# A change to a kernel

A Trainium2 kernel in raw Bass for eight cores. Each change is traced through the code before it is run; then its result is given, and at the end why.

## The inputs

From the reference program:

~~~python
D_MODEL = 4096
BATCH = 4
SEQ = 4096
DEPTH = 1
MIX_WIDTH = D_MODEL
HEAD_DIM = 128
A_WIDTH = MIX_WIDTH // 2
A_HEADS = A_WIDTH // HEAD_DIM
A_KEY_DIM = 128
A_KEY_WIDTH = A_HEADS * A_KEY_DIM
B_WIDTH = MIX_WIDTH - A_WIDTH
B_GROUP_DIM = 128
B_GROUPS = B_WIDTH // B_GROUP_DIM
GMLP_CHUNK = 128
GLA_CHUNK = 64
IN_COLS = 2 * A_KEY_WIDTH + 2 * A_WIDTH + 2 * B_WIDTH
D_FF = ((8 * D_MODEL + 3 * 256 - 1) // (3 * 256)) * 256
PLE_DIM = 256
EPS = 1e-6
kernel_name = "hymba_hgrn2_gmlp_hybrid"
def setup_inputs(seed: int = 0) -> dict:
    key = jax.random.key(seed)
    ks = jax.random.split(key, 20)
    nrm = jax.random.normal
    f32 = jnp.float32
    def gain(k, shape):
        return 1.0 + 0.01 * nrm(k, shape, f32)
    return {
        "x": nrm(ks[0], (BATCH, SEQ, D_MODEL), f32),
        "p": nrm(ks[1], (DEPTH, BATCH, SEQ, PLE_DIM), f32),
        "pre_mix_w": gain(ks[2], (DEPTH, D_MODEL)),
        "w_in": nrm(ks[3], (DEPTH, D_MODEL, IN_COLS), f32) * D_MODEL ** -0.5,
        "lb_param": nrm(ks[4], (DEPTH + 1, A_KEY_WIDTH), f32) * 0.5,
        "a_norm_w": gain(ks[5], (DEPTH, A_WIDTH)),
        "gmlp_ln_w": gain(ks[6], (DEPTH, B_WIDTH)),
        "gmlp_ln_b": 0.01 * nrm(ks[7], (DEPTH, B_WIDTH), f32),
        "w_spatial": nrm(ks[8], (DEPTH, B_GROUPS, GMLP_CHUNK, GMLP_CHUNK), f32) * GMLP_CHUNK ** -0.5,
        "b_spatial": gain(ks[9], (DEPTH, B_GROUPS, GMLP_CHUNK)),
        "w_out": nrm(ks[10], (DEPTH, MIX_WIDTH, D_MODEL), f32) * MIX_WIDTH ** -0.5,
        "post_mix_w": gain(ks[11], (DEPTH, D_MODEL)),
        "pre_ffn_w": gain(ks[12], (DEPTH, D_MODEL)),
        "w_gate": nrm(ks[13], (DEPTH, D_MODEL, D_FF), f32) * D_MODEL ** -0.5,
        "w_up": nrm(ks[14], (DEPTH, D_MODEL, D_FF), f32) * D_MODEL ** -0.5,
        "w_down": nrm(ks[15], (DEPTH, D_FF, D_MODEL), f32) * D_FF ** -0.5,
        "post_ffn_w": gain(ks[16], (DEPTH, D_MODEL)),
        "w_ple": nrm(ks[17], (DEPTH, PLE_DIM, D_MODEL), f32) * PLE_DIM ** -0.5,
        "w_ple_gate": nrm(ks[18], (DEPTH, D_MODEL, D_MODEL), f32) * D_MODEL ** -0.5,
        "post_ple_w": gain(ks[19], (DEPTH, D_MODEL)),
    }
~~~

## The kernel

This version passes the check below. Parts that the changes do not touch are left out, as marked.

~~~python
import numpy as np
import concourse.bass as bass
import concourse.mybir as mybir
from contextlib import ExitStack
from concourse.bass_utils import run_bass_kernel_spmd
F32, BF16 = mybir.dt.float32, mybir.dt.bfloat16
AF = mybir.ActivationFunctionType
ALU = mybir.AluOpType
AX = mybir.AxisListType
D = 4096
KC = 32
T = 1024
# ... lines 13 to 15 left out
NP = NJ // 2
NG = 2 * (NP - 2)
ND = KC // 2
NT = NG + 2 * ND
# ... lines 20 to 23 left out
SIGNALS = {
    "pe": {"setup": "cols resones wt rst bias", "rstd": "hones mones xones fones tones", "proj": "proj", "front": "vT kT",
           "score": "score", "update": "us", "out_a": "o oones", "value": "v", "gmlp": "u z", "mix_out": "out",
           "ramp": "ramp pramp", "mixer": "ga up", "product": "P", "down": "dn", "gate": "pg pl"},
# ... lines 28 to 37 left out
class Count:
    def __init__(self, nc, es, engine):
        self.of, self.n, self.at, self.dry = {}, {}, {}, True
        for name, things in SIGNALS[engine].items():
            sem = es.enter_context(nc.semaphore(f"{engine}_{name}"))
# ... lines 43 to 47 left out
    def inc(self, thing, *key):
        name, sem = self.of[thing]
        self.n[name] = self.n.get(name, 0) + 1
        self.at[(thing,) + key] = self.n[name]
        return sem, 1
    def when(self, thing, *key):
        return self.sem(thing), 0 if self.dry else self.at[(thing,) + key]
class Landings:
    def __init__(self, nc, es, name, n):
        self.sems = [es.enter_context(nc.semaphore(f"{name}_landed{i}")) for i in range(n)]
        self.i, self.at, self.dry = 0, {}, True
    def restart(self):
        self.i, self.dry = 0, False
    def inc(self, *key):
        n = len(self.sems)
        self.at[key] = (self.sems[self.i % n], 16 * (self.i // n + 1))
        self.i += 1
        return self.at[key][0], 16
    def when(self, *key):
        return (self.sems[0], 0) if self.dry else self.at[key]
class Dry:
    def then_inc(self, sem, n):
        return self
# ... lines 71 to 78 left out
    def wait_ge(self, sem, value):
        if self.seen.get(sem.name, 0) < value:
            self.e.wait_ge(sem, value)
            self.seen[sem.name] = value
class Ticks:
# ... lines 84 to 87 left out
    def tick(self, n=1):
        while n and self.todo:
            flow, i = self.todo[0]
            if i == flow.steps:
                self.todo.pop(0)
                continue
# ... lines 94 to 99 left out
def build(NB=2, NPB=2, chunks=CHUNKS):
# ... lines 101 to 108 left out
    w_out = din("w_out", [KC, 128, 4096])
    w_gate = din("w_gate", [NJ, 128, 4096])
    w_up = din("w_up", [NJ, 128, 4096])
    w_down = din("w_down", [KC, 128, NJ * 128])
    w_pg = din("w_pg", [KC, 128, 34 * 128])
    vecs_a = din("vecs_a", [112, 128])
    vecs_b = din("vecs_b", [128, 128])
    lnb_row = din("lnb_row", [1, 2048])
    b_sp = din("b_spatial", [1, 2048])
    w_sp = din("w_spatial", [16, 128, 128])
    y = nc.dram_tensor("y", [NB, 2, KC, 128, 512], F32, kind="ExternalOutput").ap()
    def scratch(name, shape, dt=F32):
        return nc.dram_tensor(name, shape, dt).ap()
    mixd = scratch("mixd", [2, KC, 128, 512])
    x1d = scratch("x1d", [2, KC, 128, 512])
    actd = scratch("actd", [NP, 128, 2048], BF16)
    accd = scratch("accd", [2, KC, 128, 512])
    ffd = scratch("ffd", [2, KC, 128, 512])
    td = scratch("td", [2, KC, 128, 512])
    x2d = scratch("x2d", [2, KC, 128, 512])
    rsd = scratch("rsd", [1, 2048])
    wmtd = scratch("wmtd", [128, 2048], BF16)
    biasd = scratch("biasd", [128, 2048])
    sd = scratch("sd", [128, 2048])
    with ExitStack() as es:
        def sb(name, shape, dt):
            return es.enter_context(nc.sbuf_tensor(name, shape, dt))
        ra_sb = sb("ra", [128, 64 * 512], BF16)
        rb_sb = sb("rb", [128, 64 * 512], BF16)
        wk_sb = sb("wk", [128, 77 * 512], BF16)
        cols = sb("cols", [128, 240], F32)
        lbc = sb("lbc", [128, 16], F32)
        oml = sb("oml", [128, 16], F32)
        ident = sb("ident", [128, 128], BF16)
        onesf = sb("onesf", [128, 128], F32)
        mask64 = sb("mask64", [64, 64], F32)
# ... lines 145 to 151 stand in the diff
            big, o = (ra_sb, 0) if u < 64 else (rb_sb, 64) if u < W0 else (wk_sb, W0)
            ap = big[:, (u - o) * 512:(u - o + n) * 512]
            return ap.bitcast(F32) if dt is F32 else ap
        def W(i):
            return W0 + i
        def R(i):
            return 64 * i
        def F(u):
            return uv(u, 2, F32)
        def slab(r, kc, half):
            return uv(R(r) + kc * 2 + half, 1)
        def pbf(i):
            return psum[i][:].bitcast(BF16)
        Sv = uv(W(69), 8, F32).rearrange("p (h v) -> p h v", v=128)
        identf = uv(W(62), 1, F32)[:, 0:128]
        MA, MB, XA, XB = (F(W(u)) for u in (61, 63, 65, 67))
        MACC, XACC = (MA, MB), (XA, XB)
        AC = [F(W(u)) for u in (44, 46, 73, 75)]
        EV = [F(W(u)) for u in (48, 50, 52, 54, 56, 58, 69, 71, 73, 75)]
        EP = [F(W(u)) for u in (45, 47, 49, 51, 53, 55, 57, 59, 73, 75)]
        anw = cols[:, 96:112]
        def wmix(k):
            return cols[:, k:k + 1]
        def wffn(k):
            return cols[:, 32 + k:33 + k]
        def wpmix(k):
            return cols[:, 112 + k:113 + k]
        def wpffn(k):
            return cols[:, 144 + k:145 + k]
        def wpple(k):
            return cols[:, 176 + k:177 + k]
        def stage(g):
            return 0 if g < NG else 1 + (g - NG) // ND
        def pair(g):
            return (g - NG) % ND
        def plain(g):
            return g >= NG and pair(g) == 0
# ... lines 189 to 191 left out
        def plan(stage, key, ap, u0, nu, nk, ncols):
            wat[stage + key] = len(wseq)
# ... lines 194 to 204 left out
        for bk in range(NB):
# ... lines 206 to 230 left out
            for g in range(NG):
# ... lines 232 to 234 left out
            for g in range(NG, NT):
                j0, nj = chunks[stage(g) - 1]
# ... lines 237 to 253 left out
        def operands(s, bk):
            rh, rc = (NPB + bk) % 2, 1 - (NPB + bk) % 2
            if s == 0:
                return quarters(rc), [sixteen(rh, i) for i in (1, 2, 3, 0)]
            if s == 1:
                return ([sixteen(*a) for a in ((rh, 3), (rh, 1), (rh, 2), (rc, 2))],
                        [sixteen(*a) for a in ((rc, 3), (rc, 0), (rh, 0), (rc, 1))])
            return ([sixteen(*a) for a in ((rh, 1), (rc, 0), (rh, 0), (rh, 2))],
                    [sixteen(*a) for a in ((rc, 3), (rc, 2), (rh, 3), (rc, 1))])
        def weight_sums(g, bk):
            if (g if stage(g) == 0 else g + 1) % 2 == 0:
                return [uv(W(16 + 4 * i), 4).rearrange("p (a n) -> p a n", n=512) for i in range(3)]
            return [operands(stage(g), bk)[0][1][:, 4 * i:4 * i + 4, :] for i in range(3)]
# ... lines 267 to 272 left out
        def wview(i):
            _, u0, nu, nk, ncols = wseq[i]
# ... lines 275 to 312 left out
        for bk in range(NB):
# ... lines 314 to 316 left out
        class Norm1:
# ... lines 318 to 325 left out
            def load(self, q, i):
                half, ps, kc = self.seq[i]
                j = i - len(self.bufs)
                if j >= 0:
                    _, pj, kj = self.seq[j]
                    if pj:
                        q.wait_ge(*dve.when("h", self.s, j))
                    elif kj:
# ... lines 334 to 337 left out
            def sync(self, q, i):
                nb = len(self.bufs)
                if i == 0:
                    self.gates[0](q)
                    for j in range(nb - 1):
                        self.load(q, j)
                i = self.at[i][0]
                if i is not None and i + nb - 1 < len(self.seq):
                    self.load(q, i + nb - 1)
            def scalar(self, q, i):
# ... lines 348 to 359 left out
                elif kc == 0:
# ... lines 361 to 375 left out
            def vector(self, q, i):
# ... lines 377 to 386 left out
                elif ps:
# ... lines 388 to 393 left out
        class Setup:
# ... lines 395 to 399 left out
            def sync(self, q, i):
# ... lines 401 to 406 left out
                elif i == 6:
# ... lines 408 to 414 left out
                elif i == 11:
# ... lines 416 to 424 left out
            def tensor(self, q, i):
# ... lines 426 to 433 left out
                elif i == 5:
# ... lines 435 to 437 left out
                elif 7 <= i <= 10:
# ... lines 439 to 447 left out
            def vector(self, q, i):
# ... lines 449 to 452 left out
                elif 1 <= i <= 4:
                    q.wait_ge(*pe.when("wt", i - 1))
                    q.e.tensor_copy(self.wmt[:, (i - 1) * 512:i * 512], psum[4][:]).then_inc(*dve.inc("wmt", i - 1))
                elif i == 5:
                    q.wait_ge(*pe.when("rst"))
                    q.e.tensor_copy(self.rsc[0:16, 128:256], psum[4][0:16, 0:128]).then_inc(*dve.inc("rsr"))
                elif 7 <= i <= 10:
# ... lines 460 to 462 left out
        class Last:
# ... lines 464 to 467 left out
            def load(self, q, k):
# ... lines 469 to 479 left out
            def sync(self, q, i):
                k = i // 2
                if i == 0:
                    self.sync_gate(q)
                    for j in range(len(self.sets)):
                        self.load(q, j)
                if i % 2:
# ... lines 487 to 489 left out
                    if k + len(self.sets) < KC:
                        self.load(q, k + len(self.sets))
# ... lines 492 to 510 left out
        class Sum1:
# ... lines 512 to 515 left out
            def load(self, q, i):
# ... lines 517 to 522 left out
            def sync(self, q, i):
# ... lines 524 to 529 left out
                if i < len(HALVES):
                    self.load(q, i)
# ... lines 532 to 542 left out
        class Sum2:
# ... lines 544 to 549 left out
            def load(self, q, i):
# ... lines 551 to 560 left out
            def sync(self, q, i):
                n = (i - 1) // 2
                if i == 0:
# ... lines 564 to 568 left out
                    self.load(q, 0)
                    self.load(q, 1)
                elif i % 2:
# ... lines 572 to 575 left out
                elif n + 2 < len(HALVES):
                    self.load(q, n + 2)
# ... lines 578 to 591 left out
        class FinA:
# ... lines 593 to 595 left out
            def load(self, q, k):
# ... lines 597 to 600 left out
            def sync(self, q, i):
                if i == 0:
# ... lines 603 to 609 left out
                    for k in range(5):
                        self.load(q, k)
                else:
# ... lines 613 to 615 left out
                    if k + 5 < KC:
                        self.load(q, k + 5)
# ... lines 618 to 722 left out
        for bk in range(NB - 1):
# ... lines 724 to 730 left out
        def tensor_program(e):
            q = Waits(e)
            bg = Ticks(lambda f, i: f.tensor(q, i))
            def use(*key):
                i = wat[key]
                q.wait_ge(*wl.when(i))
# ... lines 737 to 828 left out
            for bk in range(NB):
# ... lines 830 to 981 left out
                for half in range(2):
                    rb = [take() for _ in first]
# ... lines 984 to 993 left out
                for _, i in first:
# ... lines 995 to 1008 left out
                def product(g, i):
# ... lines 1010 to 1012 left out
                    (b11, b12, b21, b22), (t1, t2, t3, t4) = operands(stage(g), bk)
                    X, Q, Y = psum[g % 2][:], psum[2 + g % 2][:], psum[4 + g % 2][:]
                    if i == 1:
                        if g > 1:
                            q.wait_ge(*dve.when("c", bk, g - 2, 12))
                        out, tok, new = X, b11, True
                    elif i == 7:
# ... lines 1020 to 1022 left out
                        q.wait_ge(*dve.when("T3", bk, stage(g)))
                        out, tok, new = Q, t3, True
                    elif i == 6:
                        q.wait_ge(*act.when("r", bk, g, 1))
                        q.wait_ge(*dve.when("S2", bk, g))
                        q.wait_ge(*dve.when("T2", bk, stage(g)))
                        out, tok, new = X, t2, False
                    elif i == 2:
                        if g > 1:
                            q.wait_ge(*dve.when("c", bk, g - 2, 11))
                        out, tok, new = Y, b21, True
                    elif i == 5:
                        q.wait_ge(*act.when("r", bk, g, 2))
                        q.wait_ge(*dve.when("T1", bk, stage(g)))
                        out, tok, new = X, t1, False
                    elif i == 3:
                        q.wait_ge(*act.when("r", bk, g, 3))
                        q.wait_ge(*dve.when("S4", bk, g))
                        out, tok, new = X, b22, False
                    else:
                        q.wait_ge(*dve.when("c", bk, g, 22))
                        q.wait_ge(*dve.when("T4", bk, stage(g)))
                        out, tok, new = Q, t4, False
                    for k in range(16):
                        if i in (1, 2):
                            w = raw0[:, k + (16 if i == 2 else 0), :]
                        elif i in (7, 4):
                            w = raw1[:, k + (16 if i == 4 else 0), :]
                        else:
                            w = chunk_of({6: s2, 5: s1, 3: s4}[i], k)
                        ins = e.matmul(out, w, tok[:, k, :], start=(new and k == 0), stop=(k == 15), skip_group_check=True)
                    ins.then_inc(*pe.inc("P", bk, g, i))
                    done_with(i0, "P", bk, g, 2)
                    done_with(i1, "P", bk, g, 4)
                def eight(g):
                    raws = [use("mm", bk, "raw", g, v) for v in range(2)]
                    b11, b12, b21, b22 = operands(stage(g), bk)[0]
                    for c, b, lo, hi, seen in ((11, 4 + g % 2, b11, b21, 11), (21, 2 + g % 2, b11, b21, 21),
                                               (12, g % 2, b12, b22, 12), (22, 6, b12, b22, 22)):
                        view, i = raws[c // 10 - 1]
                        if c < 22:
# ... lines 1064 to 1070 stand in the diff
                        done_with(i, "P", bk, g, c)
                product(0, 1)
                for g in range(NT):
                    if plain(g):
                        eight(g)
                        product(g + 1, 1)
                        continue
                    for i in ORDER:
                        if i > 1:
                            product(g, i)
                        elif g + 1 < NT and not plain(g + 1):
                            product(g + 1, 1)
                banks = [6, 7, 4, 5, 0, 1, 2, 3]
                freed[6] = [(dve, "c", bk, NG + ND, 22)]
                for g in (NT - 2, NT - 1):
                    freed[g % 2] = [(dve, "c", bk, g, 12)]
                    freed[2 + g % 2] = [(dve, "c", bk, g, 21)]
                    freed[4 + g % 2] = [(dve, "c", bk, g, 11)]
                j0, nj = chunks[2]
                for d in range(KC):
                    view, i = use("mm", bk, "dn", d)
                    for half in range(2):
                        b = take()
                        bank_of["dn", bk, 2, d, half] = b
                        for k in range(nj):
                            if half and d == KC - 1 and k == nj // 2:
                                stat(MA, "f", 0, (dve, "fsum", bk, 0, KC - 1))
                            if d == 0 and half == 0 and k % 2 == 0:
                                q.wait_ge(*ld.when("act", bk, 3, k // 2))
                            ins = e.matmul(psum[b][:], view[:, k, :], uv(act_unit(bk, k // 2) + 2 * half + k % 2, 1),
                                           start=(k == 0), stop=(k == nj - 1))
                        ins.then_inc(*pe.inc("dn", bk, 2, d, half))
                        give(b, dve, "dn", bk, 2, d, half)
                    done_with(i, "dn", bk, 2, d, 1)
                pT = uv(W(69), 4).rearrange("p (k t) -> p k t", t=1024)
                first = [use("pg", bk, "pg", d) for d in range(RG)]
                def per_layer(view, d, half):
                    b = take()
                    bank_of["pl", bk, d, half] = b
                    q.wait_ge(*wl.when("p", bk))
# ... lines 1111 to 1115 left out
                for half in range(2):
                    rb = [take() for _ in first]
# ... lines 1118 to 1162 left out
        def scalar_program(e):
# ... lines 1164 to 1169 left out
            for half in range(2):
                for k in range(KC):
# ... lines 1172 to 1176 left out
                    else:
                        if k > 3:
                            q.wait_ge(*dve.when("ressum", half, k - 3))
                        elif half:
# ... lines 1181 to 1242 left out
            for bk in range(NB):
# ... lines 1244 to 1274 left out
                for g in range(16):
                    for half in range(2):
# ... lines 1277 to 1279 left out
                        elif bk == 0:
# ... lines 1281 to 1294 left out
                def state(H, c):
# ... lines 1296 to 1300 left out
                    elif H.half:
                        q.wait_ge(*dve.when("S", bk, H.u - 1, 7))
                    elif bk == 0:
# ... lines 1304 to 1357 left out
                        q.wait_ge(*pe.when("out", bk, KC - 1, half))
                    e.activation(slab(rc, k, half), xb, AF.Copy, scale=wffn(k)).then_inc(*act.inc("h2", bk, half, k))
                    e.activation(XACC[half] if k == 0 else mb, xb, AF.Square).then_inc(*act.inc("xsq", bk, half, k))
                for k in range(KC):
                    norm2(0, k)
                    if k == 4:
                        rstd(MB, "m", 1)
                rstd(XA, "x", 0)
                norm2(1, 0)
                norm2(1, 1)
                def first_silu(half):
                    for j in range(RJ):
                        q.wait_ge(*dve.when("rampr", bk, half, 2 * j))
                        e.activation(EV[2 * j], EV[2 * j], AF.Silu).then_inc(*act.inc("rsilu", bk, half, j))
                first_silu(0)
                for k in range(2, KC):
                    norm2(1, k)
                rstd(XB, "x", 1)
                first_silu(1)
                for half in range(2):
                    q.wait_ge(*dve.when("ga", bk, RJ, half))
                    e.activation(EV[2 * half], EV[2 * half], AF.Silu).then_inc(*act.inc("silu", bk, "one", half))
                def partial(g, n, i):
                    q.wait_ge(*pe.when("P", bk, g, i))
                    if g > NG + 1:
                        q.wait_ge(*sto.when("acc", bk, stage(g - 2), *tile_of(g - 2, {1: 11, 2: 21, 3: 22}[n])))
                    elif g > 1:
                        q.wait_ge(*dve.when("a", bk, g // 2 + 1, {1: 11, 2: 21, 3: 22}[n]))
                    else:
                        q.wait_ge(*dve.when("a", bk, "one", 1))
                    if g == 1 and n == 3:
                        q.wait_ge(*sto.when("act", bk, 1))
                    e.activation(EV[4 * (g % 2) + n - 1], psum[g % 2][:], AF.Copy).then_inc(*act.inc("r", bk, g, n))
                def silu(g, quarter, n):
                    if g % 2 == 0 and g < NG:
                        t = EV[n]
# ... lines 1394 to 1404 stand in the diff
                        partial(g + 1, 1, 1)
                    silu(g, 22, 2)
                    silu(g, 12, 3)
                    silu(g, 21, 1)
                for c in (22, 12):
                    q.wait_ge(*sto.when("acc", bk, 2, *tile_of(NT - 1, c)))
                q.wait_ge(*dve.when("cs", bk, NT - 1, 21))
                for i in range(2 * KC):
                    d, half = i // 2, i % 2
                    if i == 2 * KC - 1:
                        rstd(MA, "f", 0)
                    o = F(R(rc) + 2 * d) if half == 0 else EV[i % 6]
                    q.wait_ge(*dve.when("dn", bk, 2, d, half))
                    if i > 5:
                        q.wait_ge(*dve.when("fsum", bk, i % 2, (i - 4) // 2))
                    if d == 0:
                        q.wait_ge(*dve.when("x1", bk, 2 * KC - 1))
                    e.activation(MACC[half] if d == 0 else EV[6 + i % 4], o, AF.Square).then_inc(
                        *act.inc("fsq", bk, half, d))
                rstd(MB, "f", 1)
                n = 0
                def summed(d, half):
                    return dve.when("gsum", bk, d, half) if d else act.when("tsq", bk, half, 0)
                def sigmoid(d, half, pool_):
                    nonlocal n
                    e1, e2 = pool_[n % len(pool_)], pool_[(n + 1) % len(pool_)]
                    n += 2
                    q.wait_ge(*pe.when("pg" if d >= RG else "pramp", *((bk, d, half) if d >= RG else (bk, half))))
                    if (bk, d, half) in reuse:
                        pd, ph = reuse[bk, d, half]
                        q.wait_ge(*sto.when("t", bk, ph, pd))
                        q.wait_ge(*summed(pd, ph))
                    e.activation(e1, psum[bank_of["pg", bk, d, half]][:], AF.Sigmoid).then_inc(*act.inc("sig", bk, d, half))
                    return e1, e2
                def squares_of(d, half, e1, e2):
                    q.wait_ge(*dve.when("gate", bk, d, half))
# ... lines 1441 to 1488 left out
        def vector_program(e):
# ... lines 1490 to 1592 left out
            for bk in range(NB):
# ... lines 1594 to 1653 left out
                    e.tensor_tensor(H.rs, psum[4][:], H.rs, ALU.mult).then_inc(*dve.inc("on", *key))
# ... lines 1655 to 1683 left out
                for j in range(KC):
                    for half in range(2):
# ... lines 1686 to 1695 left out
                        elif half and j == 0:
# ... lines 1697 to 1738 left out
                def weight_sum(g):
# ... lines 1740 to 1745 left out
                    elif g == 1:
                        q.wait_ge(*pe.when("up", bk, RJ, 1))
                    else:
                        q.wait_ge(*pe.when("P", bk, g - 2, 22 if plain(g - 2) else 4))
                    q.wait_ge(*wl.when(i1))
                    e.tensor_tensor(s1, a21, a22, ALU.add).then_inc(*dve.inc("S1", bk, g))
                    q.wait_ge(*wl.when(i0))
# ... lines 1753 to 1757 left out
                (b11, b12, b21, b22), (t1, t2, t3, t4) = operands(0, bk)
                q.wait_ge(*act.when("h2", bk, 1, KC - 1))
                q.wait_ge(*act.when("h2", bk, 0, KC - 1))
                e.tensor_tensor(t1, b12, b11, ALU.subtract).then_inc(*dve.inc("T1", bk, 0))
                q.wait_ge(*pool.when("xsum", bk, 1, KC - 1))
                e.tensor_tensor(t3, b22, b12, ALU.subtract).then_inc(*dve.inc("T3", bk, 0))
                q.wait_ge(*dve.when("T1", bk, 0))
                e.tensor_tensor(t2, b22, t1, ALU.subtract).then_inc(*dve.inc("T2", bk, 0))
# ... lines 1766 to 1784 left out
                e.tensor_tensor(t4, b21, t2, ALU.subtract).then_inc(*dve.inc("T4", bk, 0))
                bg.add(sum1[bk])
                def quarter(g, c, tile, acc, half):
# ... lines 1788 to 1797 left out
                    else:
                        q.wait_ge(*act.when("r", bk, g, tile + 1))
                        e.tensor_tensor(t, ps, t, ALU.add).then_inc(*dve.inc("c", *key))
                        q.wait_ge(*dve.when("c", *key))
                        e.tensor_tensor(t, t, XACC[half], ALU.mult).then_inc(*dve.inc("cs", *key))
                    if g % 2:
                        p = g // 2 + 2
                        if c == 11:
                            q.wait_ge(*sto.when("act", bk, p - 1))
                            if p == 2:
                                q.wait_ge(*sto.when("act", bk, 0))
                        q.wait_ge(*act.when("silu", bk, g - 1, c))
                        q.wait_ge(*dve.when("c" if c == 12 else "cs", *key))
                        e.tensor_tensor(staged(p, c // 10 - 1, half), EV[tile], t, ALU.mult).then_inc(*dve.inc("a", bk, p, c))
                def down_quarter(g, c, tile, acc):
                    key, t, ps = (bk, g, c), EV[4 * (g % 2) + tile], psum[acc][:]
                    if c == 12 or plain(g):
                        if g > NG + 1:
                            q.wait_ge(*sto.when("acc", bk, stage(g - 2), *tile_of(g - 2, c)))
                        else:
                            q.wait_ge(*dve.when("a", bk, NP - 1, c))
                        if stage(g) == 1:
                            e.tensor_copy(t, ps).then_inc(*dve.inc("c", *key))
                        else:
                            q.wait_ge(*ld.when("acc", bk, g, c))
                            e.tensor_tensor(t, ps, AC[tile], ALU.add).then_inc(*dve.inc("c", *key))
                    else:
                        q.wait_ge(*act.when("r", bk, g, tile + 1))
                        e.tensor_tensor(t, ps, t, ALU.add).then_inc(*dve.inc("c", *key))
                        if stage(g) == 2:
                            q.wait_ge(*ld.when("acc", bk, g, c))
                            q.wait_ge(*dve.when("c", *key))
                            e.tensor_tensor(t, t, AC[tile], ALU.add).then_inc(*dve.inc("cs", *key))
                for g in range(NT):
                    if plain(g):
                        weight_sum(g + 1)
                        (b11, b12, b21, b22), (t1, t2, t3, t4) = operands(stage(g), bk)
# ... lines 1835 to 1841 stand in the diff
                        e.tensor_tensor(t2, b22, t1, ALU.subtract).then_inc(*dve.inc("T2", bk, stage(g)))
                        q.wait_ge(*dve.when("T2", bk, stage(g)))
                        e.tensor_tensor(t4, b21, t2, ALU.subtract).then_inc(*dve.inc("T4", bk, stage(g)))
                        for c, tile, b in ((11, 0, 4 + g % 2), (21, 1, 2 + g % 2), (12, 3, g % 2), (22, 2, 6)):
                            q.wait_ge(*pe.when("P", bk, g, c))
                            down_quarter(g, c, tile, b)
                        continue
                    for c, i, tile, b in ((11, 2, 0, 4 + g % 2), (22, 5, 2, 2 + g % 2), (12, 3, 3, g % 2), (21, 4, 1, 2 + g % 2)):
                        q.wait_ge(*pe.when("P", bk, g, i))
                        if stage(g):
                            down_quarter(g, c, tile, b)
                        else:
                            quarter(g, c, tile, b, c % 10 - 1)
                        if c == 22:
                            if g + 1 < NT and not plain(g + 1):
                                weight_sum(g + 1)
                            bg.tick(1)
                    if g == NG - 1:
                        bg.all()
                for c in (11, 22, 12, 21):
                    q.wait_ge(*sto.when("acc", bk, 2, *tile_of(NT - 1, c)))
                stg = EV[0:6]
                for i in range(2 * KC):
                    d, half = i // 2, i % 2
                    t = stg[i % 6]
                    if i == 2 * KC - 1:
                        add_up(0)
                    q.wait_ge(*pe.when("dn", bk, 2, d, half))
                    q.wait_ge(*ld.when("accf", bk, i))
                    o = F(R(rc) + 2 * d) if half == 0 else t
                    e.tensor_tensor(o, psum[bank_of["dn", bk, 2, d, half]][:], t, ALU.add).then_inc(
                        *dve.inc("dn", bk, 2, d, half))
                    if d:
                        todo.append((MACC[half], EV[6 + i % 4], "fsum", "fsq", (bk, half, d - 1) if d > 1 else None,
                                     (bk, half, d)))
                    add_up(2)
                add_up(0)
# ... lines 1879 to 1946 left out
        def pool_program(e):
# ... lines 1948 to 1961 left out
            def load(i):
# ... lines 1963 to 1965 left out
                e.dma_start(out=uv(u0, nu)[:, 0:nk * ncols], in_=ap).then_inc(*wl.inc(i))
            q.wait_ge(*dve.when("ressum", 0, KC - 1))
            for s in range(NPB):
                for n, i in enumerate(stage_w["pre", s]):
                    load(i)
                    if s == 0 and n == 3:
                        setup.gpsimd(q, 0)
            for bk in range(NB):
                rh = (NPB + bk) % 2
                rc = 1 - rh
                for n, i in enumerate(stage_w["vu", bk]):
                    if n == 4 and bk == 0:
                        q.wait_ge(*dve.when("S", "p", NPB * 32 - 1, 3))
                    load(i)
                for i in stage_w["hd", bk]:
                    load(i)
                ring = stage_w["mm", bk]
                raw0 = KC + 2 * RJ + 2
                for n, i in enumerate(ring):
                    if raw0 + 4 <= n < raw0 + 2 * NT and not plain((n - raw0) // 2 - 2):
# ... lines 1986 to 1988 left out
                    elif n == raw0 + 2 * NT:
                        q.wait_ge(*dve.when("S4", bk, NT - 2))
                    elif n == raw0 + 2 * NT + 1:
                        q.wait_ge(*pe.when("P", bk, NT - 1, 4))
                        q.wait_ge(*dve.when("S4", bk, NT - 1))
                    elif n == raw0 + 2 * NT + 3:
                        q.wait_ge(*dve.when("cs", bk, NT - 1, 21))
                    load(i)
# ... lines 1997 to 2005 left out
                for n, i in enumerate(ring[:RG]):
                    if n == RG - 1:
                        q.wait_ge(*pe.when("dn", bk, len(chunks) - 1, KC - 1, 1))
                    load(i)
# ... lines 2010 to 2012 left out
                e.dma_start(out=uv(W(69), 4), in_=pin[bk]).then_inc(*wl.inc("p", bk))
# ... lines 2014 to 2020 left out
                for i in ring[RG:]:
                    load(i)
        def sync_program(e):
# ... lines 2024 to 2039 left out
            for bk in range(NB):
# ... lines 2041 to 2080 left out
                        q.wait_ge(*dve.when("out", bk, j, half))
                        e.dma_start(out=mixd[half, j], in_=o).then_inc(*sto.inc("mix", bk, half, j))
                def x_load(half, k):
                    xb, mb = (EV[k % 8], None) if half == 0 else (
                        F(R(rh) + 32 + 4 * (k % 8)), F(R(rh) + 34 + 4 * (k % 8)))
                    if half == 0:
                        if k > 7:
                            q.wait_ge(*act.when("xsq", bk, 0, k - 8))
                            q.wait_ge(*act.when("h2", bk, 0, k - 8))
                        elif k == 0:
                            q.wait_ge(*dve.when("msum", bk, 0, KC - 1))
                            q.wait_ge(*dve.when("msum", bk, 1, KC - 1))
                            for j in range(KC - 5, KC):
                                q.wait_ge(*sto.when("mix", bk, 1, j))
                    else:
                        if k > 7:
                            q.wait_ge(*act.when("xsq", bk, 1, k - 8))
                            if k > 8:
                                q.wait_ge(*pool.when("xsum", bk, 1, k - 8))
                        else:
                            q.wait_ge(*pool.when("xsum", bk, 0, 17 + 2 * k))
                    e.dma_start(out=xb, in_=x[bk, half, k]).then_inc(*ld.inc("nx", bk, half, k))
                    if half:
                        q.wait_ge(*sto.when("mix", bk, 1, k))
                        e.dma_start(out=mb, in_=mixd[1, k]).then_inc(*ld.inc("nm", bk, k))
                for half in range(2):
                    for k in range(7):
                        x_load(half, k)
                    for k in range(7, KC):
                        x_load(half, k)
                bg.add(sum1[bk])
                def act_store(p):
                    if p < 2:
                        q.wait_ge(*dve.when("ramp", bk, 1, 1))
                    if p:
                        for c in (11, 12, 21, 22) if p > 1 else ():
                            q.wait_ge(*dve.when("a", bk, p, c))
# ... lines 2118 to 2130 stand in the diff
                def acc_load(g, c, tile):
                    d, half = tile_of(g, c)
                    if g == NG + ND:
                        q.wait_ge(*sto.when("x1", bk, 1, KC - 1))
                        q.wait_ge(*sto.when("act", bk, NP - 1))
                    q.wait_ge(*sto.when("acc", bk, 1, d, half))
                    e.dma_start(out=AC[tile], in_=accd[half, d]).then_inc(*ld.inc("acc", bk, g, c))
                def acc_store(g, c, tile):
                    d, half = tile_of(g, c)
                    q.wait_ge(*dve.when("cs" if stage(g) == 2 and c != 12 and not plain(g) else "c", bk, g, c))
                    e.dma_start(out=accd[half, d], in_=EV[4 * (g % 2) + tile]).then_inc(*sto.inc("acc", bk, stage(g), d, half))
                act_store(0)
                act_store(1)
                for g in range(NT):
# ... lines 2145 to 2160 stand in the diff
                            last_act_load(p)
                    if g < NG:
                        if g % 2:
                            act_store(g // 2 + 2)
                        continue
                    tiles = ((11, 0), (21, 1), (12, 3), (22, 2)) if plain(g) else ((11, 0), (22, 2), (12, 3), (21, 1))
                    if g == NG + ND:
                        for c, tile in tiles:
                            acc_load(g, c, tile)
                    for c, tile in tiles:
                        acc_store(g, c, tile)
                        if stage(g) == 2 and g + 1 < NT:
                            acc_load(g + 1, c, tile)
                stg = EV[0:6]
                def last_acc_load(i):
                    d, half = i // 2, i % 2
                    if i == 0:
                        for c in (11, 22, 12, 21):
                            q.wait_ge(*sto.when("acc", bk, 2, *tile_of(NT - 2, c)))
                    elif i in (4, 5):
                        q.wait_ge(*sto.when("acc", bk, 2, *tile_of(NT - 1, 11 if i == 4 else 21)))
                    elif i > 5:
                        dp, hp = (i - 6) // 2, i % 2
                        if hp:
                            q.wait_ge(*sto.when("ff", bk, 1, dp))
                            q.wait_ge(*act.when("fsq", bk, 1, dp))
                        else:
                            q.wait_ge(*dve.when("dn", bk, 2, dp, 0))
                    q.wait_ge(*sto.when("acc", bk, 2, d, half))
                    e.dma_start(out=stg[i % 6], in_=accd[half, d]).then_inc(*ld.inc("accf", bk, i))
                for i in range(4):
                    last_acc_load(i)
                for i in range(2 * KC):
                    d, half = i // 2, i % 2
                    q.wait_ge(*dve.when("dn", bk, 2, d, half))
                    e.dma_start(out=ffd[half, d], in_=F(R(rc) + 2 * d) if half == 0 else stg[i % 6]).then_inc(
# ... lines 2197 to 2199 left out
                def q_load(half, k):
# ... lines 2201 to 2212 left out
                    elif half and k > 7:
                        q.wait_ge(*pool.when("qh", bk, 1, k - 8))
                    elif half:
# ... lines 2216 to 2245 left out
                n = 0
                for d in range(RG, nd):
                    for half in range(2):
                        t_store(d, half, pool_)
                        bg.tick(3 if last else 5)
                bg.all()
                if last:
                    pool_ = EP[6:10]
                    n = 0
                    for half in range(2):
                        for d in range(nd, KC):
                            t_store(d, half, pool_)
                            if half:
                                bg.tick(8)
                        if half == 0:
                            bg.add(fin_a)
                    bg.all()
                    def y_load(k):
                        x2, t = F(R(rh) + 4 * (k % 16)), F(R(rh) + 4 * (k % 16) + 2)
                        if k == 0:
                            q.wait_ge(*pe.when("pg", bk, KC - 1, 1))
                        if k > 15:
                            q.wait_ge(*sto.when("y", bk, 1, k - 16))
                        q.wait_ge(*sto.when("x2", bk, k))
                        e.dma_start(out=x2, in_=x2d[1, k]).then_inc(*ld.inc("fx", bk, k))
                        q.wait_ge(*sto.when("t", bk, 1, k))
                        e.dma_start(out=t, in_=td[1, k]).then_inc(*ld.inc("ft", bk, k))
                    for k in range(16):
                        y_load(k)
                    for k in range(KC):
                        q.wait_ge(*dve.when("fa", bk, 1, k))
                        e.dma_start(out=y[bk, 1, k], in_=F(R(rh) + 4 * (k % 16))).then_inc(*sto.inc("y", bk, 1, k))
                        if k + 16 < KC:
                            y_load(k + 16)
            for b in range(NB):
                for half in range(2):
# ... lines 2282 to 2288 stand in the diff
            count.restart()
        @block.tensor
        def _(e):
            tensor_program(e)
        @block.vector
        def _(e):
            vector_program(e)
        @block.scalar
        def _(e):
            scalar_program(e)
        @block.gpsimd
        def _(e):
            pool_program(e)
        @block.sync
        def _(e):
            sync_program(e)
    return nc
def blocks_t(a):
    n = a.shape[0] // T
    return np.ascontiguousarray(a.reshape(n, 2, 512, KC, 128).transpose(0, 1, 3, 4, 2))
def col_blocks(w):
    k, n = w.shape
    return np.ascontiguousarray(w.reshape(k // 128, 128, n // 128, 128).transpose(2, 1, 0, 3)).reshape(n // 128, 128, k)
def make_in_maps(inputs, NB, NPB, ncores, seq):
    g = lambda k: np.ascontiguousarray(np.asarray(inputs[k], dtype=np.float32))
    x = g("x")
    p = g("p")[0]
    w_in = g("w_in")[0]
    vecs_a = np.concatenate([g("pre_mix_w")[0].reshape(32, 128), g("pre_ffn_w")[0].reshape(32, 128),
                             g("lb_param").reshape(32, 128), g("a_norm_w")[0].reshape(16, 128)], 0)
    vecs_b = np.concatenate([g("post_mix_w")[0].reshape(32, 128), g("post_ffn_w")[0].reshape(32, 128),
                             g("post_ple_w")[0].reshape(32, 128), g("gmlp_ln_w")[0].reshape(16, 128),
                             g("gmlp_ln_b")[0].reshape(16, 128)], 0)
    w_v = w_in[:, 10240:].reshape(4, 8, 128, 4, 512).transpose(3, 0, 2, 1, 4)
    shared = {
        "w_in": col_blocks(w_in[:, :10240]), "w_v": np.ascontiguousarray(w_v).reshape(16, 128, 4096),
# ... lines 2325 to 2331 left out
    NT = NB * T
    nhalf = seq // NT
    for c in range(ncores):
        b, hf = divmod(c, nhalf)
        m = dict(shared)
        m["x"] = blocks_t(x[b, hf * NT:(hf + 1) * NT])
        m["p"] = np.ascontiguousarray(p[b, hf * NT:(hf + 1) * NT].reshape(NB, T, 2, 128).transpose(0, 3, 2, 1)
# ... lines 2339 to 2341 left out
        else:
            m["xp"] = blocks_t(x[b, hf * NT - NPB * T:hf * NT])
        maps.append(m)
    return maps
def kernel(**inputs):
    NB, NPB = 2, 2
# ... lines 2348 to 2356 left out
~~~

## The check

Each version is built for the chip and then run in the instruction-level simulator with its race detector on. The run must end, and the outputs must be finite and agree with the reference within bounds. A version can fail by a data race, a semaphore race, a deadlock, NaN or inf, wrong values, a read of memory that it has not written, or a refusal by the build. The simulator fills memory that was never written with NaN and refuses most reads of bytes that still belong to an earlier tile.

## Change 1, to the kernel above

~~~diff
--- before.py
+++ after.py
@@ -145,7 +145,7 @@
         st = sb("st", [128, 112], F32)
         psum = [es.enter_context(nc.psum_tensor(f"ps{i}", [128, 512], F32)) for i in range(8)]
         pe, dve, act, pool = (Count(nc, es, n) for n in ("pe", "dve", "act", "pool"))
-        wl, ld, sto = (Landings(nc, es, n, k) for n, k in (("w", 8), ("load", 40), ("store", 40)))
+        wl, ld, sto, qua = (Landings(nc, es, n, k) for n, k in (("w", 8), ("load", 36), ("store", 40), ("quarter", 4)))
         block = es.enter_context(nc.Block())
         W0 = 128
         def uv(u, n, dt=BF16):
@@ -1064,7 +1064,7 @@
                             q.wait_ge(*dve.when("c", bk, g - 2, seen))
                         for k in range(KC):
                             if k % 16 == 0:
-                                q.wait_ge(*ld.when("act", bk, stage(g), k // 16, c % 10 - 1))
+                                q.wait_ge(*qua.when(bk, stage(g), k // 16, c % 10 - 1))
                             ins = e.matmul(psum[b][:], view[:, k, :], (lo if k < 16 else hi)[:, k % 16, :], start=(k == 0),
                                            stop=(k == KC - 1))
                         ins.then_inc(*pe.inc("P", bk, g, c))
@@ -1394,11 +1394,34 @@
                         q.wait_ge(*dve.when("c" if quarter == 12 else "cs", bk, g, quarter))
                         e.activation(t, t, AF.Silu).then_inc(*act.inc("silu", bk, g, quarter))
                 partial(0, 1, 1)
+                def act_load(s, kh, half, b):
+                    p0 = 16 * (s - 1) + 8 * kh
+                    for p in range(p0, p0 + 8):
+                        q.wait_ge(*sto.when("act", bk, p))
+                    e.dma_start(out=b.rearrange("p (k v) n -> p k (v n)", v=2),
+                                in_=actd[p0:p0 + 8, :, half * 1024:(half + 1) * 1024].rearrange("k p n -> p k n")).then_inc(
+                        *qua.inc(bk, s, kh, half))
                 for g in range(NT):
                     if plain(g):
                         partial(g + 1, 1, 1)
                         continue
                     partial(g, 2, 6)
+                    if g + 1 < NT and plain(g + 1):
+                        n11, n12, n21, n22 = operands(stage(g + 1), bk)[0]
+                        if g == NG - 1:
+                            act_load(1, 0, 0, n11)
+                            act_load(1, 1, 0, n21)
+                            partial(g, 3, 5)
+                            act_load(1, 0, 1, n12)
+                            q.wait_ge(*pe.when("P", bk, g, 3))
+                            act_load(1, 1, 1, n22)
+                        else:
+                            act_load(2, 0, 0, n11)
+                            act_load(2, 1, 0, n21)
+                            act_load(2, 0, 1, n12)
+                            partial(g, 3, 5)
+                            act_load(2, 1, 1, n22)
+                        continue
                     silu(g, 11, 0)
                     partial(g, 3, 5)
                     if g + 1 < NT and not plain(g + 1):
@@ -1835,7 +1858,7 @@
                         q.wait_ge(*pe.when("P", bk, g - 1, 4))
                         for k in range(2):
                             for half in range(2):
-                                q.wait_ge(*ld.when("act", bk, stage(g), k, half))
+                                q.wait_ge(*qua.when(bk, stage(g), k, half))
                         e.tensor_tensor(t1, b12, b11, ALU.subtract).then_inc(*dve.inc("T1", bk, stage(g)))
                         e.tensor_tensor(t3, b22, b12, ALU.subtract).then_inc(*dve.inc("T3", bk, stage(g)))
                         q.wait_ge(*dve.when("T1", bk, stage(g)))
@@ -2118,13 +2141,6 @@
                         if p == 1:
                             q.wait_ge(*dve.when("a", bk, "one", 1))
                     e.dma_start(out=actd[p], in_=uv(W(69 if p == 1 else 73), 4)).then_inc(*sto.inc("act", bk, p))
-                def act_load(s, kh, half, b):
-                    p0 = 16 * (s - 1) + 8 * kh
-                    for p in range(p0, p0 + 8):
-                        q.wait_ge(*sto.when("act", bk, p))
-                    e.dma_start(out=b.rearrange("p (k v) n -> p k (v n)", v=2),
-                                in_=actd[p0:p0 + 8, :, half * 1024:(half + 1) * 1024].rearrange("k p n -> p k n")).then_inc(
-                        *ld.inc("act", bk, s, kh, half))
                 def last_act_load(p):
                     q.wait_ge(*sto.when("act", bk, ND * 2 + p))
                     e.dma_start(out=uv(act_unit(bk, p), 4), in_=actd[ND * 2 + p]).then_inc(*ld.inc("act", bk, 3, p))
@@ -2145,16 +2161,7 @@
                     bg.tick(1)
                     if g == NG - 1:
                         bg.all()
-                    if g + 1 < NT and plain(g + 1):
-                        (b11, b12, b21, b22), _ = operands(stage(g + 1), bk)
-                        for i, kh, half, b in (((7, 0, 0, b11), (6, 1, 0, b21), (5, 0, 1, b12), (3, 1, 1, b22)) if g == NG - 1
-                                               else ((1, 0, 0, b11), (7, 1, 0, b21), (6, 0, 1, b12), (2, 1, 1, b22))):
-                            if i == 1:
-                                q.wait_ge(*pe.when("P", bk, g - 1, 4))
-                            else:
-                                q.wait_ge(*pe.when("P", bk, g, i))
-                            act_load(stage(g + 1), kh, half, b)
-                    elif g == NT - 1:
+                    if g == NT - 1:
                         for p in range(chunks[2][1] // 2):
                             if p % 4 == 0:
                                 q.wait_ge(*pe.when("P", bk, g, (1, 7, 2)[p // 4]))
@@ -2282,7 +2289,7 @@
                     for k in range(KC):
                         q.wait_ge(*sto.when("y", b, half, k))
         programs = (tensor_program, vector_program, scalar_program, pool_program, sync_program)
-        counts = (pe, dve, act, pool, wl, ld, sto)
+        counts = (pe, dve, act, pool, wl, ld, sto, qua)
         for program in programs:
             program(Dry())
         for count in counts:
~~~

### Trace

1. The diff, hunk by hunk.
 - Semaphores: `ld` shrinks from 40 to 36, and a new `qua` of 4 is named `quarter_landed0..3`.
 - `eight`: the wait on `ld` "act" with key (stage, kh, half) becomes a wait on `qua`.
 - Scalar program: a new `act_load`, and a branch for g with `plain(g + 1)` that issues four loads into n11, n21, n12, n22 and ends with `continue`.
 - Vector program, plain g: four waits move from `ld` to `qua`.
 - Sync program: the old `act_load` and its calls at g with `plain(g + 1)`, with their `pe` P waits, are removed.
 - `counts` gains `qua`.

2. Constants. D_FF is 43 * 256 = 11008, so NJ = 86 and NP = 43. Then NG = 82, ND = 16 and NT = 114. Plain g are 82 and 98, so the new branch runs at g = 81 and g = 97. The stages load p 0..15 and 16..31 of `actd`.

3. Does `continue` drop needed scalar work? It skips `silu(g, 11, 0)`, three later `silu` calls and the guarded `partial(g + 1, 1, 1)`. `silu` acts only under `if g % 2 == 0 and g < NG`; 81 is odd and 97 is past NG. The guarded partial needs `not plain(g + 1)`. Both arms keep `partial(g, 3, 5)`, and `partial(g + 1, 1, 1)` for g = 81 and 97 was not due. Nothing is lost.

4. What must the loads at g = 81 wait for? For s = 1, b11 = (rh, 3), b21 = (rh, 2), b12 = (rh, 1), b22 = (rc, 2). In stage 0 those are t3, t2, t1 and part of rc. The readers are product 7 (t3), 6 (t2), 5 (t1), and 3 (b22) with 2 (b21) in rc. The removed waits were 7, 6, 5, 3.
 The new code waits P(81, 6) inside `partial(g, 2, 6)`, then loads n11 and n21. It waits P(81, 5) inside `partial(g, 3, 5)`, then loads n12. It waits P(81, 3) explicitly, then loads n22. "P" is one counter incremented by TensorE alone, and the Trainium skill states that matmuls complete in program order, so a wait on 6 covers 7 if 7 is issued first.

5. Is 7 issued before 6, and 2 before 5? `ORDER` is left out. The removed sync calls waited in the sequence 7, 6, 5, 3 and in the sequence P(g-1, 4), 7, 6, 2, and `product` spells its cases 1, 7, 6, 2, 5, 3, 4. The vector loop consumes products 2, 5, 3, 4 in that sequence. Every printed line is consistent with 7, 6, 2, 5, 3, 4, though none fixes it.

6. Loads at g = 97. For s = 2, b11 = (rh, 1), b21 = (rh, 0), b12 = (rc, 0), b22 = (rh, 2). In stage 1 those are b12 (holding weight sums), t3, t2 and b21.
 Sums for g = 97: (97 + 1) % 2 == 0, so they lie at W(16). Those for g = 96 lie in (rh, 1) and are finished at P(96, 4), which P(97, 6) covers. (rh, 0) needs 7 and (rc, 0) needs 6; both are covered. (rh, 2) needs 2 and is loaded after `partial(g, 3, 5)`, that is after P(97, 5).
 Could VectorE write new sums over n11? At g = 97 `weight_sum(98)` is skipped because 98 is plain. At 98 `weight_sum(99)` gives (99 + 1) % 2 == 0, which is W(16). No conflict there.

7. The sums of g = 81 lie in stage 0's b12, which is k below 16 in half 1 of rc. If `sixteen(rc, 2)` is units 32..47, it is kc 16..23, outside that quarter. The helper bodies are left out, but the destinations and the wait on 3 are those of the removed call.

8. `qua` values. Per block the issue sequence is (0,0), (1,0), (0,1), (1,1) at stage 1, then the same at stage 2, all on the ACT queue. Load 0 gives sem 0 value 16, load 4 gives sem 0 value 32, and block 1 goes on to 48 and 64. Can two loads share a semaphore in flight? Load 4 follows ACT's wait on P(97, 6). TensorE reached that only after `eight(82)` waited on all four keys of stage 1. Block 1 follows in the same way. One DMA at a time per semaphore, so the Trainium skill's warning about two DMAs in flight on one semaphore does not apply.

9. Dry pass. `qua.when` runs in the tensor program before the scalar program's `inc`. `Landings.when` returns 0 while dry, `restart` is now called through `counts`, and `at` keeps the keys for the real pass. Keys match: `(bk, s, kh, half)` against `(bk, stage(g), k // 16, c % 10 - 1)` and `(bk, stage(g), k, half)`.

10. Is there a cycle? ACT at g = 81 waits `sto` act 0..15 before `partial(g, 3, 5)`. Sync issues store p at g = 2(p - 2) + 1, so store 15 is issued at g = 27. At g = 97 the highest is p = 31, at g = 59. ACT's wait on P(81, 3) needs r 3, which ACT issued just before it, and S4 of g = 81, which VectorE adds during g = 80. TensorE waits on `qua` only after all products of g. No wait returns to ACT.

11. What did the removed sync waits guard besides the loads? Afterwards sync runs `act_store(42)`, which waits "a" itself, then `acc_store`, which waits "c" or "cs". At g = 98 `acc_load` waits x1, act 42 and acc. Each has its own wait. The next block's overwrite of `actd` waits on later VectorE results, after VectorE passed all `qua` waits, so the DRAM reads are finished.

12. Is the DMA legal from ACT? The Trainium skill has plain DMA on SP or ACT as HWDGE. 128 partitions give 16 engines; each gets 8 partitions * 8 runs of 2 KiB, far below the descriptor limit. The shape is the removed one.

13. `ld` at 36 semaphores: can load i + 36 be issued while load i is in flight? `y_load` prefetches 16 pairs, 32 loads. `y_load(18)` is loads 36 and 37 and follows fa of k = 2, while loads 0 and 1 were consumed by fa of k = 0. In `x_load`, half 1's k is loads 32 + 2k and 33 + 2k, which for k from 2 to 17 meet half 0's k' = 2k - 4 and 2k - 3; those are past, by the waits `pool.when("xsum", bk, 0, 17 + 2 * k)`, which reach 31 at k = 7. Around g = 113 there are about 4 acc, 11 act and 4 to 6 accf loads, near 21. `Last`, `FinA` and `q_load` bodies are partly left out. `FinA` prefetches five k and the printed `q_load` distance in half 1 is 8, so a depth of 36 is not indicated. The total of semaphores is unchanged: 80 landings before and after.

14. Weighing. No printed line yields a fault. The riskiest new access is the load of n22 at g = 97, closed by the wait on P(97, 5) in `partial(g, 3, 5)`, given product 2 before 5. Next is the shorter `ld` ring, where a semaphore race would need load i + 36 issued with nothing that orders it after load i. The forecast is that the version passes.

Verdict before the run: it passes the check (chance of passing: 84 in 100).

### Result

The version passed the check. It also gave the right result on a Trainium2 chip.

## Why change 1 passed

A near version failed with a data race:

~~~text
RaceCondition: Single-core race (core 0)
READ(ra) without proper synchronization with prior op WRITE(ra) that updates quarter_landed0 to 16, but this READ only waited on quarter_landed0 >= 0. The prior op is SDMA packets on HWDGE queue of Activation (qActDynamicHW) engines 0,1,2,3,4,5,6,7,8,9,10,11,12,13,14,15 (#0 on engine 0).
Prior Instruction I-86708 : ACT DMACopy out=[dt.bfloat16@ra_set+24576:[[32768, 128], [1024, 8], [1, 1024]]] in=[dt.bfloat16@actd_set:[[2048, 128], [262144, 8], [1, 1024]]] queue=qActDynamicHW mode=Copy oob_is_err=True cce_op=AluOpType.bypass single_packet=False ant_dge_precooked=True  update:S[quarter_landed0]+=16
[cut]
~~~

From that version to this one:

~~~diff
--- before.py
+++ after.py
@@ -2290,5 +2290,5 @@
                         q.wait_ge(*sto.when("y", b, half, k))
         programs = (tensor_program, vector_program, scalar_program, pool_program, sync_program)
-        counts = (pe, dve, act, pool, wl, ld, sto)
+        counts = (pe, dve, act, pool, wl, ld, sto, qua)
         for program in programs:
             program(Dry())
~~~

The change gives the four quarter loads their own `Landings` object, so its planning state has to be reset like the others. While `dry` is true, `when` returns `(self.sems[0], 0)`. `wait_ge` emits a wait only if `self.seen.get(sem.name, 0) < value`, so a value of 0 emits nothing. `restart` clears `dry`, and it is called only for members of `counts`. The line that keeps this right is `counts = (pe, dve, act, pool, wl, ld, sto, qua)`.

The near version omits `qua` there, so every `qua.when` in `eight` and in the vector program vanished. Its message fits: the read of `ra` "only waited on quarter_landed0 >= 0" against a DMA that raises the semaphore to 16. The DMA writes `ra` from element 24576, unit 48, for 16 units, from the start of `actd`. That is `act_load(1, 0, 0, n11)` of block 0. The message does not name the reader; likely it is the first matmul of `eight(82)` or the `T1` subtraction.

The overwrite side holds through `partial(g, 2, 6)`, `partial(g, 3, 5)` and the wait on `"P", bk, g, 3`. Given the order of products read in step 5, which the left-out `ORDER` sets, ACT issues each load after the matmuls that read the old quarter, since matmuls complete in program order (step 4).

The trace in hindsight. The forecast was right. Step 9 decided it: it saw that `restart` reaches `qua` through `counts`, exactly what the near version lacks. Step 13 is false in "80 landings before and after": with `wl` counted, the `Landings` objects hold 8 + 40 + 40 = 88 before and 8 + 36 + 40 + 4 = 88 after, so the total is indeed unchanged. Step 5 rested on the left-out `ORDER`, step 7 on the unprinted `sixteen` and `quarters`, and step 13 partly on the left-out loads of `Last` and `FinA`. The pass settles for the checker that neither the overwrites nor the 36-deep ring race. The message's offset agrees with step 7's reading, 16 units per index. The chip's right result is a separate run.

To carry over. When waits move to a new counter object in a kernel that is traced once dry and once for real, check that the object is in the list that gets restarted, since otherwise its waits keep value 0 and are never emitted.
